# A change to a kernel

A Trainium2 kernel in raw Bass. Each change is traced through the code before it is run; then its result is given, and at the end why.

## The inputs

From the reference program:

~~~python
D_MODEL = 1024
BATCH = 1
SEQ = 2048
DEPTH = 2
DEC_BATCH = 8
DEC_SEQ = 8
PAST_LEN = 2048
PAGE_SIZE = 128
HEAD_DIM = 64
D_MIX = D_MODEL
H_SB = 6
H_DSA = 6
H_DSA_KV = 2
D_SB = H_SB * HEAD_DIM
D_DSA = H_DSA * HEAD_DIM
D_CONV = D_MIX - D_SB - D_DSA
D_DSA_KV = H_DSA_KV * HEAD_DIM
CONV_W = 3
N_IDX_HEADS = 8
IDX_DIM = 64
TOPK_MAX = 256
Q_BLOCK = 128
ROPE_THETA = 10000.0
LN_EPS = 1e-5
DN_ALPHA = (2 * DEPTH) ** 0.25
DN_BETA = (8 * DEPTH) ** -0.25
IN_SPLITS = (D_CONV, D_CONV, D_CONV, D_CONV,
             D_SB, D_SB, D_SB, D_SB,
             D_DSA, D_DSA_KV, D_DSA_KV, D_DSA,
             N_IDX_HEADS * IDX_DIM, IDX_DIM, N_IDX_HEADS)
D_IN = sum(IN_SPLITS)
kernel_name = 'hymba_conv_stickbreak_dsa_step'
_drawn_inputs = setup_inputs
def setup_inputs(seed: int = 0) -> dict:
    key = jax.random.key(seed)
    ks = jax.random.split(key, 12)
    n_pages = PAST_LEN // PAGE_SIZE
    n_used = DEC_BATCH * n_pages
    n_pool = n_used + n_used // 4
    f32 = jnp.float32
    x_prompt = jax.random.normal(ks[0], (BATCH, SEQ, D_MODEL), f32)
    x_sample = jax.random.normal(ks[1], (DEC_BATCH, DEC_SEQ, D_MODEL), f32)
    cache_sb_kv = jax.random.normal(ks[2], (DEPTH, n_pool, PAGE_SIZE, 2, H_SB, HEAD_DIM), f32)
    cache_dsa_kv = jax.random.normal(ks[3], (DEPTH, n_pool, PAGE_SIZE, 2, H_DSA_KV, HEAD_DIM), f32)
    cache_dsa_kidx = jax.random.normal(ks[4], (DEPTH, n_pool, PAGE_SIZE, IDX_DIM), f32)
    state_conv = jax.random.normal(ks[5], (DEPTH, DEC_BATCH, CONV_W - 1, D_CONV), f32)
    page_table = jax.random.permutation(ks[6], n_pool)[:n_used].reshape(DEC_BATCH, n_pages).astype(jnp.int32)
    w_in = jax.random.normal(ks[7], (DEPTH, D_MODEL, D_IN), f32) * D_MODEL ** -0.5
    conv_w = jax.random.normal(ks[8], (DEPTH, CONV_W, D_CONV), f32) * CONV_W ** -0.5
    w_out = jax.random.normal(ks[9], (DEPTH, D_MIX, D_MODEL), f32) * (D_MIX ** -0.5 * DN_BETA)
    ln_g = 1.0 + 0.02 * jax.random.normal(ks[10], (DEPTH, D_MODEL), f32)
    ln_b = 0.02 * jax.random.normal(ks[11], (DEPTH, D_MODEL), f32)
    return {'x_prompt': x_prompt, 'x_sample': x_sample,
            'cache_sb_kv': cache_sb_kv, 'cache_dsa_kv': cache_dsa_kv,
            'cache_dsa_kidx': cache_dsa_kidx, 'state_conv': state_conv,
            'page_table': page_table,
            'w_in': w_in, 'conv_w': conv_w, 'w_out': w_out, 'ln_g': ln_g, 'ln_b': ln_b}
def setup_inputs(seed=0):
    import zlib
    import numpy as np
    out = dict(_drawn_inputs(seed))
    spreads = {}
    factors = {'cache_dsa_kv': 3.023, 'cache_dsa_kidx': 3.227}
    for name, (base, spread) in spreads.items():
        noise = np.random.default_rng([zlib.crc32(name.encode()), seed]).standard_normal(out[name].shape)
        drawn = base * np.exp(spread * noise) if base else spread * noise
        out[name] = jnp.asarray(drawn.astype(out[name].dtype))
    for name, factor in factors.items():
        out[name] = (out[name] * factor).astype(out[name].dtype)
    return out
~~~

## The kernel

This version passes the check below. Parts that the changes do not touch are left out, as marked.

~~~python
from contextlib import ExitStack
import concourse.bass as bass
from concourse import mybir
ALU = mybir.AluOpType
ACT = mybir.ActivationFunctionType
F32 = mybir.dt.float32
I32 = mybir.dt.int32
AX_X = mybir.AxisListType.X
ds = bass.ds
P = 128
D = 1024
KC = D // P
DEPTH = 2
SEQ = 2048
NT = SEQ // P
NB, NQ = 8, 8
NS = NB * NQ
# ... lines 18 to 22 left out
TOPK = 256
# ... lines 24 to 34 left out
OUT_OF_REACH = -3.0e38
# ... lines 36 to 40 left out
NKEY = SEQ + NQ
SPG = NPG + 1
SC_OFF = [64 * t * (t + 1) for t in range(NT + 1)]
def build(nc, ins, outs):
# ... lines 45 to 53 left out
    SGD = nc.dram_tensor("stick_gateT", (384, SEQ), F32).ap()
# ... lines 55 to 59 left out
    SBD = nc.dram_tensor("sample_bias", (NS, NKEY), F32).ap()
# ... lines 61 to 69 left out
    with ctx:
        def raw_sem(name):
            return ctx.enter_context(nc.semaphore(name))
        credited, credit = [], {}
        def sem(name, ring=1):
            s = raw_sem(name)
            credited.append((s, ring))
            credit[s.name] = ring
            return s
        def sems(name, n):
            return [sem(f"{name}{i}") for i in range(n)]
        ident = ctx.enter_context(nc.sbuf_tensor("ident", [P, P], F32))
# ... lines 82 to 89 left out
        psum = ctx.enter_context(nc.psum_tensor("banks", [P, 8 * FREE], F32))
        bank = [psum[:, i * FREE:(i + 1) * FREE] for i in range(8)]
        def carver():
            at = [0]
            def carve(n):
                at[0] += n
                assert at[0] <= ARENA, at[0]
                return arena[:, at[0] - n:at[0]]
            return carve
        s_bar, s_near = raw_sem("barrier"), raw_sem("wait_passed")
        def at(s, count):
            return count + credit[s.name]
# ... lines 102 to 142 left out
        SCW, XTC = SC_OFF[NT], ROWS
        W_AT = SCW + NKEY + 1 + 96
        def scores_region(carve):
            sc, scs = carve(SCW), carve(NKEY + 1)[:, 0:NKEY]
            state = carve(96)
            return sc, scs, state
        carve = carver()
        sc, scs, sel_state = scores_region(carve)
        fbits, flip = (sel_state[:, 17 * k:17 * k + 17].bitcast(I32) for k in range(2))
        thr, cnt, need = (sel_state[:, 17 * k:17 * k + 17] for k in range(2, 5))
# ... lines 153 to 162 left out
        s_x = sems("x_loaded", 2)
        s_ff, s_fe = sems("transposed_in_psum", 2), sems("transposed_in_sbuf", 2)
        s_a1f, s_a1e = sem("index_columns_in_psum"), sem("index_columns_in_sbuf")
        s_rp, s_dup = sem("index_rope_steps"), sem("index_key_twice")
        s_ks = sems("index_rows_stored", 3)
# ... lines 168 to 189 left out
        def index_sync(sp, l):
# ... lines 191 to 193 left out
            for t in range(NT + 3):
                if t <= NT:
                    if t >= 2:
                        sp.wait_ge(s_ff[1], at(s_ff[1], l * NF + XFILL[t - 2] + 1))
                    sp.dma_start(xn[t % 2][0:rows_of(t), :], x_rows(l, t)).then_inc(s_x[t % 2], 16)
                if t >= 2:
# ... lines 200 to 204 left out
                    else:
                        sp.dma_start(s_ki_r[l], iqn[r][0:NS, 512:576]).then_inc(s_ks[r], 16)
                        sp.wait_ge(s_a1e, at(s_a1e, l * 17 + 17))
                        sp.dma_start(HS[:, IQ:IQ + 576], iqn[r][0:NS, 0:576]).then_inc(s_ks[r], 16)
                        sp.dma_start(HS[:, IW:DIN], iqn[r][0:NS, 640:648]).then_inc(s_ks[r], 16)
            for r in range(3):
                sp.wait_ge(s_ks[r], at(s_ks[r], 16 * (l + 1) * (KSTORES[r] + (KS_EXTRA if r == NT % 3 else 0))))
        def index_tensor(pe, l):
# ... lines 213 to 223 left out
            for s in range(NT + 3):
# ... lines 225 to 238 left out
                if 1 <= s <= NT:
# ... lines 240 to 248 left out
                    nc.tensor.transpose(bank[3][:, 0:P], r[:, 512:640], ident[:]).then_inc(s_ff[1], 1)
# ... lines 250 to 261 left out
        def index_scalar(act, l):
            def take_x(t):
                f = l * NF + XFILL[t]
                for j in range(2):
                    act.wait_ge(s_ff[j], at(s_ff[j], f + 1))
                    nc.scalar.copy(xT[:, 4 * j:4 * j + 4, t * P:t * P + rows_of(t)],
                                   bank[2 + j].rearrange("p (c t) -> p c t", c=4)[:, :, 0:rows_of(t)]).then_inc(s_fe[j], 1)
            take_x(0)
            i = 0
            for s in range(NT + 3):
# ... lines 272 to 285 left out
                if 1 <= s <= NT:
# ... lines 287 to 291 left out
                    nc.scalar.copy(iqT[t % 2], bank[2].rearrange("p (c q) -> p c q", c=4)).then_inc(s_fe[0], 1)
                    act.wait_ge(s_ff[1], at(s_ff[1], f + 1))
                    nc.scalar.copy(ikT[:, t * P:(t + 1) * P], bank[3][:, 0:P]).then_inc(s_fe[1], 1)
# ... lines 295 to 322 left out
        def rope(engine, queue, v, r, cosb, sinb, step, before):
            a, b = v[:, :, 0:32], v[:, :, 32:64]
            engine.tensor_tensor(r[:, 0], a, cosb, ALU.mult).then_inc(step, 1)
            engine.tensor_tensor(r[:, 1], b, sinb, ALU.mult).then_inc(step, 1)
            engine.tensor_tensor(r[:, 2], b, cosb, ALU.mult).then_inc(step, 1)
            engine.tensor_tensor(r[:, 3], a, sinb, ALU.mult).then_inc(step, 1)
            queue.wait_ge(step, at(step, before + 4))
            engine.tensor_tensor(a, r[:, 0], r[:, 1], ALU.subtract).then_inc(step, 1)
            engine.tensor_tensor(b, r[:, 2], r[:, 3], ALU.add).then_inc(step, 1)
# ... lines 332 to 356 left out
        carve = carver()
        sc, scs, sel_state = scores_region(carve)
# ... lines 359 to 366 left out
        s_xk, s_xq = sems("x_keys_loaded", 2), sems("x_query_loaded", 2)
        s_xtf, s_xte2 = sems("x_keysT_in_psum", 2), sems("x_keysT_in_sbuf", 2)
# ... lines 369 to 387 left out
        def sindex_sync(sp, l):
            def load(b, u):
# ... lines 390 to 398 left out
                sp.dma_start(xq[u][0:NS, :], HS[ds(r0, NQ), IQ:IK].rearrange("q (h d) -> h q d", h=HIDX)).then_inc(s_xq[u], 16)
                sp.dma_start(xw[u][0:NS, 0:1], HS[ds(r0, NQ), IW:DIN].rearrange("q h -> h q"),
                             allow_slow_non_contiguous=True).then_inc(s_xq[u], 16)
# ... lines 402 to 419 left out
            sp.dma_start(scs[0:NS, :], SCD[:, :]).then_inc(s_xld, 16)
            sp.wait_ge(s_xld, at(s_xld, 16 * (l + 1)))
            sp.sem_inc(s_near, 1)
        def sindex_tensor(pe, l):
            def body(b, u, i):
# ... lines 425 to 427 left out
                for j in range(-(-SPG // 4)):
                    pe.wait_ge(s_xte2[j % 2], at(s_xte2[j % 2], XU[j % 2] * n + j // 2))
                    pe.sem_inc(s_near, 1)
                    for q in range(4 * j, min(SPG, 4 * j + 4)):
                        k = nc.tensor.transpose(bank[j % 2][0:HD, (q % 4) * P:(q % 4 + 1) * P], xk[u][:, q, :], ident[:])
# ... lines 433 to 436 left out
                nc.tensor.transpose(bank[2][0:HD, 0:NS], xq[u][0:NS, :], ident[0:NS, 0:NS]).then_inc(s_xqf, 1)
# ... lines 438 to 441 left out
                for c in range(NX + 1):
                    if c < NX:
# ... lines 444 to 446 left out
                        nc.tensor.matmul(bank[3 + c % 2][0:NS, 0:e - a], xqT[0:HD, :], xkT[0:HD, a:e],
                                         start=True, stop=True).then_inc(s_xz, 1)
                    if c > 0:
# ... lines 450 to 453 left out
                        nc.tensor.matmul(bank[5 + (c - 1) % 2][0:NQ, 0:e - a], xsel[0:NS, :], xr[(c - 1) % 2][0:NS, 0:e - a],
                                         start=True, stop=True).then_inc(s_xo, 1)
            by_pairs(pe, body)
        def sindex_scalar(act, l):
            def body(b, u, i):
                n = l * NB + b
                for j in range(-(-SPG // 4)):
                    w = (min(SPG, 4 * j + 4) - 4 * j) * P
                    act.wait_ge(s_xtf[j % 2], at(s_xtf[j % 2], XU[j % 2] * n + j // 2 + 1))
                    nc.scalar.copy(xkT[0:HD, j * FREE:j * FREE + w], bank[j % 2][0:HD, 0:w]).then_inc(s_xte2[j % 2], 1)
                act.wait_ge(s_xqf, at(s_xqf, n + 1))
                nc.scalar.copy(xqT[0:HD, :], bank[2][0:HD, 0:NS]).then_inc(s_xqe, 1)
                if not (isinstance(b, int) and b == NB - 1):
                    sample_keys_load(act, l, b + 1, 1 - u, HALF)
                for c, (a, e) in enumerate(XCH):
# ... lines 469 to 473 left out
                    nc.scalar.activation(xr[c % 2][0:NS, 0:e - a], bank[3 + c % 2][0:NS, 0:e - a], ACT.Relu).then_inc(s_xrl, 1)
            sample_keys_load(act, l, 0, 0, HALF)
            by_pairs(act, body)
        def sindex_vector(dve, l):
            def body(b, u, i):
# ... lines 479 to 482 left out
                nc.vector.tensor_scalar(xsel[0:NS, :], hsel[:], xw[u][0:NS, 0:1], None, ALU.mult).then_inc(s_xsel, 1)
                dve.wait_ge(s_xst, at(s_xst, 16 * n))
                for c, (a, e) in enumerate(XCH):
# ... lines 486 to 488 left out
        def sindex_gpsimd(pool, l):
            for u in range(2):
                nc.gpsimd.memset(xk[u][:, NPG, :], 0.0).then_inc(s_xm0, 1)
            with pool.Fori(0, NB) as b:
# ... lines 493 to 495 left out
                v = xs_row[0:NQ, SEQ:NKEY]
                nc.gpsimd.affine_select(out=v, in_=v, compare_op=ALU.is_ge, fill=OUT_OF_REACH, base=0,
                                        pattern=[[-1, NQ]], channel_multiplier=1).then_inc(s_xm, 1)
        carve = carver()
        sc, scs, sel_state = scores_region(carve)
        carve(KC * XTC)
        cs = carve(17 * HD).rearrange("p (t d) -> p t d", t=17)
        W2 = [carve(KC * FREE).rearrange("p (c n) -> p c n", c=KC) for _ in range(2)]
        NHB = 4
# ... lines 505 to 511 stand in the diff
        CHUNKS = ("sk", "c0", "c1", "dq", "dkv", "sv", "sq", "sg", "dg")
        WD = {"sk": 384, "c0": 512, "c1": 512, "dq": 384, "dkv": 256, "sv": 384, "sq": 384, "sg": 384, "dg": 384}
        COL = {"sk": SK, "dq": DQ, "dkv": DK, "sv": SV, "sq": SQ, "sg": SG, "dg": DG}
        PERM = ("dq", "dg")
        PUNITS = []
        for name in CHUNKS:
# ... lines 518 to 525 left out
        TRU = [i for i, (name, kind, t, _) in enumerate(PUNITS) if name in NTB and t < NT]
# ... lines 527 to 544 left out
        for i in range(NPU):
            PSTEPS.append(PSTEPS[-1] + pool_steps(i))
            PSTORED.append([n + (i % NHB == k) * unit_stores(i) for k, n in enumerate(PSTORED[-1])])
# ... lines 548 to 550 left out
        W2USES = [sum(w_loads(name) for name in CHUNKS[v::2]) for v in range(2)]
        s_w2 = sems("w_chunk_loaded", 2)
        s_cw, s_pcv = sem("conv_weights_loaded"), sem("conv_state_stored")
        s_pm, s_pe, s_pp = sem("h_in_psum"), sem("h_in_sbuf", 4), sem("h_pool_steps")
        s_hs = sems("h_stored", NHB)
        s_tp, s_te2, s_ts = sem("rows_transposed"), sem("rowsT_in_sbuf", 2), sems("rowsT_stored", 2)
        s_bit, s_cnt = sem("bit_steps"), sem("scores_counted", 2)
# ... lines 558 to 563 stand in the diff
        def scores(t):
            return scs[0:NS, :] if t == NT else sc[:, SC_OFF[t]:SC_OFF[t + 1]]
        def project_sync(sp, l):
            def load_w(c):
                name = CHUNKS[c]
                if c >= 2:
# ... lines 570 to 576 left out
                elif name in ("c0", "c1"):
                    for j, col in enumerate((CC, CH, CB, CG)):
# ... lines 579 to 584 left out
            for b in range(2):
                sp.dma_start(cwT[:, b, :], conv_w[l].rearrange("k c -> c k")[b * P:(b + 1) * P, :],
                             allow_slow_non_contiguous=True).then_inc(s_cw, 16)
            def store(i):
# ... lines 589 to 598 left out
                if kind == "F":
                    toks = slice(t * FREE, (t + 1) * FREE)
                    if name in ("c0", "c1"):
                        f = P * (name == "c1")
                        sp.dma_start(YTD[f:f + P, toks], h).then_inc(st, 16)
                        if t == 3:
                            sp.dma_start(p_conv[l, 0, :, f:f + P].rearrange("k c -> c k"), ub[1][:, FREE:FREE + 2],
                                         allow_slow_non_contiguous=True).then_inc(s_pcv, 16)
                    else:
                        dst = {"sq": QTD, "sg": SGD, "dg": DGD}[name]
                        sp.dma_start(dst[j * P:(j + 1) * P, toks], h).then_inc(st, 16)
                elif name in ("c0", "c1"):
                    f = P * (name == "c1")
                    sp.dma_start(US[l, :, 2:2 + NQ, f:f + P], h[0:NS, 0:P]).then_inc(st, 16)
                    sp.dma_start(HS[:, CB + f:CB + f + P], h[0:NS, 2 * P:3 * P]).then_inc(st, 16)
                elif name in ("sk", "sv"):
# ... lines 615 to 617 left out
                    else:
                        sp.dma_start(s_sb_r[l, :, a:a + 384], h[0:NS, 0:384]).then_inc(st, 16)
                elif name == "dkv":
                    if t < NT:
                        sp.dma_start(p_dsa_r[l, r0:r0 + P, :], h[:, 0:256]).then_inc(st, 16)
                    else:
                        sp.dma_start(s_dsa_r[l], h[0:NS, 0:256]).then_inc(st, 16)
                elif name in PERM and t == NT:
                    v = h[0:NS, 0:384].rearrange("p (c g d) -> p c g d", c=3, g=2)
# ... lines 627 to 629 left out
                elif t == NT:
                    sp.dma_start(HS[:, COL[name]:COL[name] + 384], h[0:NS, 0:384]).then_inc(st, 16)
            for i in range(NPU + TLAG):
# ... lines 633 to 638 left out
                if i - TLAG in TRU:
                    n = TRU.index(i - TLAG)
                    name, kind, t, _ = PUNITS[i - TLAG]
# ... lines 642 to 650 left out
        def project_tensor(pe, l):
            for i in range(NPU + TLAG):
                if i < NPU:
                    name, kind, t, j = PUNITS[i]
                    c = CHUNKS.index(name)
                    if i == UFIRST[name]:
                        loads = sum(w_loads(CHUNKS[e]) for e in range(c % 2, c + 1, 2))
                        pe.wait_ge(s_w2[c % 2], at(s_w2[c % 2], 16 * (l * W2USES[c % 2] + loads)))
# ... lines 659 to 678 left out
        def project_scalar(act, l):
            for i in range(NPU + TLAG):
                if i < NPU:
# ... lines 682 to 697 left out
                    elif name in ("c0", "c1") and kind == "T":
                        nc.scalar.copy(h[0:r, 0:384], b[0:r, 0:384])
                        nc.scalar.activation(h[0:r, 384:512], b[0:r, 384:512], ACT.Silu).then_inc(s_pe, 1)
                    else:
                        nc.scalar.copy(h[0:r, 0:w], b[0:r, 0:w]).then_inc(s_pe, 1)
                if i - TLAG in TRU:
# ... lines 704 to 707 left out
                    nc.scalar.copy(tb[n % 2][:, 0:w], bank[4 + n % 2][:, 0:w]).then_inc(s_te2, 1)
        def project_gpsimd(pool, l):
            pool.wait_ge(s_cw, at(s_cw, 32 * (l + 1)))
            for i in range(NPU):
# ... lines 712 to 714 left out
                r = P if kind == "F" else rows_of(t)
# ... lines 716 to 724 left out
                elif kind == "T":
                    nc.gpsimd.tensor_tensor(h[0:r, 0:P], h[0:r, 0:P], h[0:r, P:2 * P], ALU.mult).then_inc(s_pp, 1)
                    nc.gpsimd.tensor_tensor(h[0:r, 2 * P:3 * P], h[0:r, 2 * P:3 * P], h[0:r, 3 * P:4 * P], ALU.mult).then_inc(s_pp, 1)
                else:
# ... lines 729 to 736 left out
                    nc.gpsimd.tensor_tensor(u[:, 2:FREE + 2], hc, hh, ALU.mult).then_inc(s_pp, 1)
# ... lines 738 to 742 left out
                    nc.gpsimd.tensor_scalar(hc, u[:, 2:FREE + 2], cwT[:, b, 2:3], None, ALU.mult).then_inc(s_pp, 1)
                    n += 1
                    for k in (1, 0):
                        pool.wait_ge(s_pp, at(s_pp, n))
                        nc.gpsimd.tensor_scalar(rC_flat[:, 0:FREE], u[:, k:FREE + k], cwT[:, b, k:k + 1], None, ALU.mult).then_inc(s_pp, 1)
                        n += 1
                        pool.wait_ge(s_pp, at(s_pp, n))
                        nc.gpsimd.tensor_tensor(hc, hc, rC_flat[:, 0:FREE], ALU.add).then_inc(s_pp, 1)
                        n += 1
                    for x in (hcb, hcg):
                        pool.wait_ge(s_pp, at(s_pp, n))
                        nc.gpsimd.tensor_tensor(hc, hc, x, ALU.mult).then_inc(s_pp, 1)
                        n += 1
        def count(dve, t, n, out):
            r, v = rows_of(t), scores(t)
            dve.wait_ge(s_cnt, at(s_cnt, n - 1))
            nc.vector.tensor_scalar(out[0:r, 0:v.shape[-1]], v, thr[0:r, t:t + 1], 0.0,
                                    ALU.is_ge, ALU.add, accum_out=cnt[0:r, t:t + 1]).then_inc(s_cnt, 1)
        NCOUNT = (NBIT + 1) * NSEL
        NSTEP = 3 + 3 * NBIT
        def select_vector(dve, l):
            b0, n = l * NSTEP, l * (NCOUNT + NSEL)
            nc.vector.memset(cnt, 0.0).then_inc(s_bit, 1)
            nc.vector.memset(thr, 0.0).then_inc(s_bit, 1)
            dve.wait_ge(s_bit, at(s_bit, b0 + 2))
            for j, t in enumerate(SELTILES):
                count(dve, t, n + j, dummy[j % 2])
            dve.wait_ge(s_cnt, at(s_cnt, n + NSEL))
            nc.vector.tensor_scalar(fbits, cnt, TOPK - 0.5, -1.0, ALU.is_lt, ALU.mult).then_inc(s_bit, 1)
            dve.wait_ge(s_bit, at(s_bit, b0 + 3))
            nc.vector.tensor_scalar(thr.bitcast(I32), fbits, 1 << 30, None, ALU.bitwise_xor).then_inc(s_bit, 1)
            for k in range(NBIT):
                b = NBIT - 1 - k
                n += NSEL
                dve.wait_ge(s_bit, at(s_bit, b0 + 4 + 3 * k))
                for j, t in enumerate(SELTILES):
                    count(dve, t, n + j, dummy[j % 2])
                dve.wait_ge(s_cnt, at(s_cnt, n + NSEL))
                nc.vector.tensor_scalar(flip, cnt, TOPK - 0.5, float(1 << b), ALU.is_ge, ALU.mult).then_inc(s_bit, 1)
                dve.wait_ge(s_bit, at(s_bit, b0 + 5 + 3 * k))
                if b:
                    nc.vector.scalar_tensor_tensor(thr.bitcast(I32), flip, 1 << (b - 1), fbits, ALU.bitwise_xor,
                                                   ALU.bitwise_xor).then_inc(s_bit, 1)
                    nc.vector.tensor_tensor(fbits, fbits, flip, ALU.bitwise_xor).then_inc(s_bit, 1)
                    dve.wait_ge(s_bit, at(s_bit, b0 + 7 + 3 * k))
# ... lines 788 to 811 stand in the diff
        s_bt, s_bc, s_bv = sem("productsT_in_psum", 3), sem("productsT_in_sbuf", 1), sem("products_applied", 2)
        s_by = sem("stick_y_gated", 2)
        TL, VL, GL = 2, 3, 4
        def chunk_width(i):
            p, t, c = SUNITS[i]
            return width(t, c)
        def diagonal(i):
            p, t, c = SUNITS[i]
            return c == t // 4
# ... lines 821 to 827 stand in the diff
                if p >= 2:
                    sp.wait_ge(s_bv, at(s_bv, l * NSU + (p - 1) * SPAIR))
                    sp.wait_ge(s_by, at(s_by, l * 48 + (p - 1) * NT))
                rows = slice(p * P, (p + 1) * P)
# ... lines 832 to 843 stand in the diff
                sp.wait_ge(s_by, at(s_by, l * 48 + 4 * (g + 1)))
                sp.dma_start(YTD[256 + p * P:256 + (p + 1) * P, q * FREE:(q + 1) * FREE], byo[g % 2]).then_inc(s_bys[g % 2], 16)
                if g == 3:
# ... lines 847 to 857 stand in the diff
                if n < NSU:
                    p, t, c = SUNITS[n]
# ... lines 860 to 866 stand in the diff
                        k = nc.tensor.matmul(bank[2 * (n % 2) + h][:, FREE - w:FREE], bQT[u][a:a + HD, t * P:(t + 1) * P],
                                             bKT[u][a:a + HD, c * FREE:c * FREE + w], start=True, stop=True)
                    k.then_inc(s_bz, 1)
                if 0 <= n - TL < NSU:
                    m = n - TL
# ... lines 872 to 877 stand in the diff
                    k.then_inc(s_bt, 1)
                if 0 <= n - VL:
                    m = n - VL
                    p, t, c = SUNITS[m]
                    w = chunk_width(m)
                    g = 16 * p + t
                    pe.wait_ge(s_bc, at(s_bc, L0 + m + 1))
                    if diagonal(m):
                        pe.wait_ge(s_bd, at(s_bd, 6 * l + (3, 4, 6)[p]))
                        pe.wait_ge(s_by, at(s_by, l * 48 + g - 1))
                    for b in range(w // P):
                        kt = 4 * c + b
                        for h in range(2):
                            a = h * HD
                            k = nc.tensor.matmul(bank[6 + g % 2][a:a + HD, 0:P], bdV[p % 2][:, kt, a:a + HD], stayT[m % 2][:, h, b * P:(b + 1) * P],
                                                 start=(diagonal(m) and b == 0), stop=(c == 0 and b == w // P - 1), skip_group_check=True)
                    k.then_inc(s_bv, 1)
        def stick_scalar(act, l):
            L0 = l * NSU
            for n in range(NSU + TL):
                if n < NSU:
                    w = chunk_width(n)
                    z = 2 * (n % 2) * FREE
                    act.wait_ge(s_bz, at(s_bz, L0 + n + 1))
                    act.wait_ge(s_bs1, at(s_bs1, 2 * (L0 + n - 2)))
# ... lines 903 to 908 stand in the diff
                    act.wait_ge(s_bt, at(s_bt, L0 + m + 1))
                    act.wait_ge(s_bv, at(s_bv, L0 + m - 1))
                    nc.scalar.copy(stayT[m % 2][:, :, 0:w], psum[:, 4 * FREE:6 * FREE].rearrange("p (h k) -> p h k", h=2)[:, :, 0:w]).then_inc(s_bc, 1)
        def stick_gpsimd(pool, l):
            L0 = l * NSU
            for u in range(3):
                nc.gpsimd.memset(keep[u][:, :, FREE:FREE + 1], 1.0).then_inc(s_b1, 1)
            for u in range(2):
# ... lines 917 to 923 stand in the diff
                nc.gpsimd.tensor_tensor(bdV[u], bdV[u], bV[u], ALU.subtract).then_inc(s_bd, 1)
            for n in range(NSU):
                if n % SPAIR == SPAIR - 2 and n // SPAIR + 1 < NPAIR:
                    differences(n // SPAIR + 1)
                if diagonal(n):
                    v = keep[n % 3][:, :, FREE - P:FREE]
                    pool.wait_ge(s_bk, at(s_bk, L0 + n + 1))
                    nc.gpsimd.affine_select(out=v, in_=v, compare_op=ALU.is_ge, fill=1.0, base=-1,
# ... lines 932 to 965 stand in the diff
            for n in range(NSU + GL):
                if n < NSU:
                    p, t, c = SUNITS[n]
                    a = FREE - chunk_width(n)
                    dve.wait_ge(s_bk, at(s_bk, L0 + n + 1))
                    if diagonal(n):
                        dve.wait_ge(s_bm, at(s_bm, l * DIAGS[NSU] + DIAGS[n + 1]))
                    dve.wait_ge(s_bt, at(s_bt, L0 + n - 2))
                    for h in range(2):
                        first = 1.0
                        if not diagonal(n):
                            b = FREE - chunk_width(n - 1)
                            dve.wait_ge(s_bs1, at(s_bs1, 2 * (L0 + n - 1) + h + 1))
# ... lines 979 to 994 stand in the diff
        dkT = carve(SEQ)
        dvn = carve(SEQ).rearrange("p (t c) -> p t c", t=NT)
        dqT, dgT = ([carve(3 * FREE).rearrange("p (c q) -> p c q", c=3) for _ in range(2)] for _ in range(2))
        dyo = [carve(3 * FREE).rearrange("p (c q) -> p c q", c=3) for _ in range(2)]
        lg = [carve(2 * SEQ).rearrange("p (g k) -> p g k", g=2) for _ in range(4)]
        pT = [carve(1024).rearrange("p (g k) -> p g k", g=2) for _ in range(2)]
        mx = [carve(8).rearrange("p (g k) -> p g k", g=2) for _ in range(2)]
        nm = [carve(2) for _ in range(2)]
        rs, ri = ([carve(2) for _ in range(4)] for _ in range(2))
        DJOBS = [(t, c) for t in range(NT) for c in range(3)]
        NDJ = len(DJOBS)
        DUNITS = [(e, k) for e, (t, c) in enumerate(DJOBS) for k in range(t // 4 + 1)]
# ... lines 1007 to 1009 left out
        s_dq, s_dys = sems("d_queries_loaded", 2), sems("d_y_stored", 2)
# ... lines 1011 to 1035 left out
        def sparse_tensor(pe, l):
            U0, J0 = l * NDU, l * NDJ
            pe.wait_ge(s_dk, at(s_dk, 16 * (l + 1)))
            for e in range(NDJ + DL):
# ... lines 1040 to 1042 left out
                for x in range(max(len(ks), len(js) + (f >= 0))):
# ... lines 1044 to 1056 left out
                    if x < len(js):
# ... lines 1058 to 1061 left out
                        for g in range(2):
                            for b in range(w // P):
                                k = nc.tensor.transpose(bank[4 + g][:, b * P:(b + 1) * P], lg[f % 4][:, g, x * FREE + b * P:x * FREE + (b + 1) * P], ident[:])
# ... lines 1065 to 1081 left out
        def sparse_scalar(act, l):
            U0, J0 = l * NDU, l * NDJ
            for e in range(NDJ + DL):
                f = e - DL
                if f >= 0:
                    for x in range(DFIRST[f + 1] - DFIRST[f]):
# ... lines 1088 to 1091 left out
                        nc.scalar.copy(pT[i % 2][:, :, 0:w], psum[:, 4 * FREE:6 * FREE].rearrange("p (h k) -> p h k", h=2)[:, :, 0:w]).then_inc(s_dc, 1)
                if e < NDJ:
                    w = (DJOBS[e][0] + 1) * P
                    act.wait_ge(s_dx, at(s_dx, J0 + e + 1))
                    for g in range(2):
                        nc.scalar.activation(lg[e % 4][:, g, 0:w], lg[e % 4][:, g, 0:w], ACT.Exp, bias=nm[e % 2][:, g:g + 1],
                                             accum_out=rs[e % 4][:, g:g + 1]).then_inc(s_de, 1)
        def sparse_gpsimd(pool, l):
            J0 = l * NDJ
            for e in range(NDJ):
                w = (DJOBS[e][0] + 1) * P
                pool.wait_ge(s_dr, at(s_dr, J0 + e + 1))
                for g in range(2):
                    nc.gpsimd.tensor_scalar(lg[e % 4][:, g, 0:w], lg[e % 4][:, g, 0:w], ri[e % 4][:, g:g + 1], None, ALU.mult).then_inc(s_dn, 1)
        def sparse_vector(dve, l):
            U0, J0 = l * NDU, l * NDJ
            for e in range(NDJ + DL + 1):
                if e < NDJ:
# ... lines 1110 to 1113 left out
                    for i in range(DFIRST[e], DFIRST[e + 1]):
# ... lines 1115 to 1117 left out
                        for g in range(2):
                            nc.vector.tensor_tensor_reduce(lg[e % 4][:, g, x * FREE:x * FREE + w], bank[2 * (i % 2) + g][:, 0:w],
                                                           sc[:, SC_OFF[t] + x * FREE:SC_OFF[t] + x * FREE + w],
                                                           1.0, OUT_OF_REACH, ALU.add, ALU.max, accum_out=mx[e % 2][:, g, x:x + 1]).then_inc(s_db, 1)
# ... lines 1122 to 1124 left out
                    nc.vector.tensor_scalar(nm[e % 2], nm[e % 2], -1.0, None, ALU.mult).then_inc(s_dx, 1)
# ... lines 1126 to 1130 left out
                if e >= DL + 1:
# ... lines 1132 to 1137 left out
                    nc.vector.tensor_tensor(dyo[q % 2][:, c, t % 4 * P:(t % 4 + 1) * P], bank[6 + f % 2][:, 0:P],
                                            dgT[q % 2][:, c, t % 4 * P:(t % 4 + 1) * P], ALU.mult).then_inc(s_dy, 1)
        carve = carver()
# ... lines 1141 to 1153 left out
        s_akv, s_aq = sems("a_pages_loaded", 2), sems("a_rows_loaded", 2)
        NKV, NAQ = 2 * SPG, 18
        s_aqf, s_aqe = sem("a_qT_in_psum"), sem("a_qT_in_sbuf")
        s_akf, s_ake = sems("a_kT_in_psum", 2), sems("a_kT_in_sbuf", 2)
# ... lines 1158 to 1161 left out
        s_arf, s_are = sems("a_ring_filled", 2), sems("a_ring_read", 2)
# ... lines 1163 to 1169 left out
        def sattn_sync(sp, l):
            def load(b, u):
# ... lines 1172 to 1182 left out
                for h in range(HSB):
                    rows = slice(h * NQ, (h + 1) * NQ)
                    a, g = h % 2 * HD, h // 3 * HD
                    sp.dma_start(aq[u][rows, a:a + HD], HS[ds(r0, NQ), SQ + h * HD:SQ + (h + 1) * HD]).then_inc(s_aq[u], 16)
                    sp.dma_start(aq2[u][rows, g:g + HD], HS[ds(r0, NQ), DQ + h * HD:DQ + (h + 1) * HD]).then_inc(s_aq[u], 16)
                    sp.dma_start(abias[u][rows, :], SBD[ds(b * NQ, NQ), :]).then_inc(s_aq[u], 16)
            def store(b):
# ... lines 1190 to 1192 left out
                for h in range(HSB):
                    rows = slice(h * NQ, (h + 1) * NQ)
                    g = h // 3 * HD
                    sp.dma_start(YS[ds(b * NQ, NQ), h * HD:(h + 1) * HD], ayb[rows, h * HD:(h + 1) * HD]).then_inc(s_ays, 16)
                    sp.dma_start(YS[ds(b * NQ, NQ), 384 + h * HD:384 + (h + 1) * HD], ayc[rows, g:g + HD]).then_inc(s_ays, 16)
# ... lines 1198 to 1218 left out
        def sattn_tensor(pe, l):
            def body(b, u, i):
# ... lines 1221 to 1226 left out
                nc.tensor.transpose(bank[0][:, HQ:2 * HQ], aq2[u][0:HQ, :], ident[0:HQ, 0:HQ]).then_inc(s_aqf, 1)
# ... lines 1228 to 1287 left out
        def sattn_scalar(act, l):
            def body(b, u, i):
                n = l * NB + b
                act.wait_ge(s_aqf, at(s_aqf, n + 1))
                nc.scalar.copy(aqT, bank[0][:, 0:2 * HQ]).then_inc(s_aqe, 1)
                for j in range(0, SPG, 2):
# ... lines 1294 to 1296 left out
                    nc.scalar.copy(aKT[0], bank[1][:, 0:384]).then_inc(s_ake[0], 1)
# ... lines 1298 to 1303 left out
                for i_ in range(5):
# ... lines 1305 to 1307 left out
                    nc.scalar.copy(adkT[:, i_ * FREE:i_ * FREE + w], bank[6 + r][:, 0:w]).then_inc(s_are[r], 1)
# ... lines 1309 to 1316 left out
                nc.scalar.activation(alg[0:HQ, 0:NKEY], alg[0:HQ, 0:NKEY], ACT.Exp, bias=anm[0:HQ], accum_out=ars[0:HQ]).then_inc(s_ap, 1)
                for i_ in range(2):
                    w = (min(SPG, 9 * i_ + 9) - 9 * i_) * HQ
                    act.wait_ge(s_arf[i_], at(s_arf[i_], n * 6 + 6))
                    nc.scalar.copy(apT[:, i_ * 9 * HQ:i_ * 9 * HQ + w], bank[6 + i_][:, 0:w]).then_inc(s_are[i_], 1)
            by_two(act, body)
        def sattn_vector(dve, l):
            def body(b, u, i):
# ... lines 1325 to 1337 left out
                nc.vector.tensor_tensor(v, v, newmask[:], ALU.mult).then_inc(s_asm, 1)
                for j in range(NPG - 1, -1, -1):
                    dve.wait_ge(s_asm, at(s_asm, n * (NPG + 1) + NPG - j))
                    nc.vector.tensor_tensor(asum[:, j * HQ:(j + 1) * HQ], asum[:, (j + 1) * HQ:(j + 2) * HQ],
                                            asp[:, (j + 1) * HQ:(j + 2) * HQ], ALU.add).then_inc(s_asm, 1)
# ... lines 1343 to 1365 left out
        carve = carver()
# ... lines 1367 to 1514 left out
        def _(sp):
# ... lines 1516 to 1532 left out
        def _(pe):
# ... lines 1534 to 1549 left out
        def _(act):
# ... lines 1551 to 1569 left out
        def _(dve):
# ... lines 1571 to 1587 left out
        def _(pool):
# ... lines 1589 to 1628 left out
    for i, shape in enumerate(OUTS):
# ... lines 1630 to 1633 left out
~~~

## The check

Each version is built for the chip and then run in the instruction-level simulator with its race detector on. The run must end, and the outputs must be finite and agree with the reference within bounds. A version can fail by a data race, a semaphore race, a deadlock, NaN or inf, wrong values, a read of memory that it has not written, or a refusal by the build. The simulator fills memory that was never written with NaN and refuses most reads of bytes that still belong to an earlier tile. The race detector takes semaphore waits and drains, with what follows from them, as order. Queue order serves between TensorE's matmuls and transposes, except in the row-tile case below; on another engine it does not order a compute instruction's write after an earlier compute instruction's read, whatever the distance. It also counts as data races, when nothing orders them, two engines on one PSUM bank and 32-partition quadrant, reads included; two matmuls from different row tiles of one tiling mode into one bank and quadrant; and two Pool instructions in which different Q7 cores both read or both write the same 16 partitions, the cores being counted from each operand's start partition. A wait on an engine's compute instruction covers its earlier compute instructions. Most reads of SBUF or PSUM bytes last written under another tensor's name are refused, padding included.

## Change 1, to the kernel above

~~~diff
--- before.py
+++ after.py
@@ -505,7 +505,10 @@
         hb = [carve(FREE) for _ in range(NHB)]
         rC_flat = carve(768)
         rC = rC_flat.rearrange("p (a h d) -> p a h d", a=4, h=6)
-        dummy = [carve(516).bitcast(mybir.dt.uint8) for _ in range(2)]
+        junk = carve(1032)
+        dummy = [junk[:, 516 * v:516 * v + 516].bitcast(mybir.dt.uint8) for v in range(2)]
+        eqb, cum = junk.bitcast(mybir.dt.bfloat16), carve(1030).bitcast(mybir.dt.uint16)
+        s_sel = sem("select_steps")
         tb = [carve(384) for _ in range(2)]
         ub = [carve(FREE + 2) for _ in range(2)]
         cwT = carve(6).rearrange("p (b k) -> p b k", b=2)
@@ -558,6 +561,7 @@
         SELTILES = list(range(2, NT + 1))
         NSEL = len(SELTILES)
         NBIT = 31
+        NSTAT = 1 + 5 * NSEL
         TLAG = 2
         def rows_of(t):
             return NS if t == NT else P
@@ -788,24 +792,44 @@
                 else:
                     nc.vector.tensor_tensor(thr.bitcast(I32), fbits, flip, ALU.bitwise_xor).then_inc(s_bit, 1)
                     dve.wait_ge(s_bit, at(s_bit, b0 + 6 + 3 * k))
+            n0, b = l * (NCOUNT + NSEL) + NCOUNT, l * NSTAT
+            for j, t in enumerate(SELTILES):
+                r, v = rows_of(t), scores(t)
+                dve.wait_ge(s_cnt, at(s_cnt, n0 + j - 1))
+                nc.vector.tensor_scalar(dummy[j % 2][0:r, 0:v.shape[-1]], v, thr[0:r, t:t + 1], 0.0,
+                                        ALU.is_gt, ALU.add, accum_out=cnt[0:r, t:t + 1]).then_inc(s_cnt, 1)
+            dve.wait_ge(s_cnt, at(s_cnt, n0 + NSEL))
+            nc.vector.tensor_scalar(need, cnt, -1.0, float(TOPK), ALU.mult, ALU.add).then_inc(s_sel, 1)
+            for j, t in enumerate(SELTILES):
+                r, v = rows_of(t), scores(t)
+                e, c = eqb[0:r, 0:v.shape[-1]], cum[0:r, 0:v.shape[-1]]
+                dve.wait_ge(s_sel, at(s_sel, b + 1 + 5 * j))
+                nc.vector.tensor_scalar(e, v, thr[0:r, t:t + 1], None, ALU.is_equal).then_inc(s_sel, 1)
+                dve.wait_ge(s_sel, at(s_sel, b + 2 + 5 * j))
+                nc.vector.tensor_tensor_scan(c, e, e, 0.0, ALU.add, ALU.max).then_inc(s_sel, 1)
+                dve.wait_ge(s_sel, at(s_sel, b + 3 + 5 * j))
+                nc.vector.scalar_tensor_tensor(e, c, need[0:r, t:t + 1], e, ALU.is_gt, ALU.mult).then_inc(s_sel, 1)
+                dve.wait_ge(s_sel, at(s_sel, b + 4 + 5 * j))
+                nc.vector.scalar_tensor_tensor(v, v, thr[0:r, t:t + 1], e, ALU.is_ge, ALU.subtract).then_inc(s_sel, 1)
+                dve.wait_ge(s_sel, at(s_sel, b + 5 + 5 * j))
+                nc.vector.tensor_scalar(v, v, 1.0, -OUT_OF_REACH, ALU.subtract, ALU.mult).then_inc(s_sel, 1)
         carve = carver()
         sc, scs, sel_state = scores_region(carve)
-        eqb, cum = carve(NKEY // 2 + 2).bitcast(mybir.dt.bfloat16), carve(NKEY + 1)
         bQT, bKT, bSG = ([carve(SEQ) for _ in range(2)] for _ in range(3))
         bV, bdV = ([carve(SEQ).rearrange("p (t c) -> p t c", t=NT) for _ in range(2)] for _ in range(2))
-        bVl = [carve(NT) for _ in range(2)]
+        bVl = [carve(P)[0:NT, :] for _ in range(2)]
+        bVlT = [carve(NT) for _ in range(2)]
         keep, stay = ([carve(2 * 513).rearrange("p (h k) -> p h k", h=2) for _ in range(3)] for _ in range(2))
         stayT = [carve(1024).rearrange("p (h k) -> p h k", h=2) for _ in range(2)]
         byo = [carve(FREE) for _ in range(2)]
-        s_sel, s_bs = sem("select_steps"), sem("sample_bias_stored")
-        NSTAT = 1 + 5 * NSEL
-        EVERY = 2
         NPAIR = HSB // 2
         SUNITS = [(p, t, c) for p in range(NPAIR) for t in range(NT) for c in range(t // 4, -1, -1)]
         NSU = len(SUNITS)
         SPAIR = NSU // NPAIR
         SLAST = {16 * p + t: SUNITS.index((p, t, 0)) for p in range(NPAIR) for t in range(NT)}
-        s_bl, s_bys = sems("stick_pair_loaded", 2), sems("stick_y_stored", 2)
+        s_bl, s_bvl, s_bgl = sems("stick_qk_loaded", 2), sems("stick_values_loaded", 2), sems("stick_gate_loaded", 2)
+        s_bys, s_bs = sems("stick_y_stored", 2), sem("sample_bias_stored")
+        s_blt, s_blc = sem("last_values_in_psum"), sem("last_values_in_sbuf")
         s_bz, s_bk, s_bm = sem("stick_z_in_psum"), sem("keep_ready", 2), sem("keep_masked")
         s_bs1, s_bd = sem("stick_scanned", 6), sem("value_steps_ready")
         s_b1 = sem("carry_column_set")
@@ -821,7 +845,7 @@
         DIAGS = [0]
         for i in range(NSU):
             DIAGS.append(DIAGS[-1] + diagonal(i))
-        PLOADS = [14, 7]
+        PUSES = (2, 1)
         def stick_sync(sp, l):
             def load(p):
                 u = p % 2
@@ -832,12 +856,13 @@
                 sp.dma_start(bKT[u], KTD[rows, :]).then_inc(s_bl[u], 16)
                 sp.dma_start(bQT[u], QTD[rows, :]).then_inc(s_bl[u], 16)
                 v = p_sb_r[l, :, 384 + p * P:384 + (p + 1) * P].rearrange("(t p) c -> p t c", p=P)
-                sp.dma_start(bV[u], v).then_inc(s_bl[u], 16)
-                sp.dma_start(bdV[u][1:P, :, :], v[0:P - 1, :, :]).then_inc(s_bl[u], 16)
-                sp.dma_start(bdV[u][0:1, 1:NT, :], v[P - 1:P, 0:NT - 1, :]).then_inc(s_bl[u], 16)
-                sp.dma_start(bVl[u], v[P - 1, :, :].rearrange("t c -> c t"), allow_slow_non_contiguous=True).then_inc(s_bl[u], 16)
-                sp.dma_start(bSG[u], SGD[rows, :]).then_inc(s_bl[u], 16)
+                sp.dma_start(bVl[u], v[P - 1, :, :]).then_inc(s_bvl[u], 16)
+                sp.dma_start(bV[u], v).then_inc(s_bvl[u], 16)
+                sp.dma_start(bdV[u][1:P, :, :], v[0:P - 1, :, :]).then_inc(s_bvl[u], 16)
+                sp.dma_start(bdV[u][0:1, 1:NT, :], v[P - 1:P, 0:NT - 1, :]).then_inc(s_bvl[u], 16)
+                sp.dma_start(bSG[u], SGD[rows, :]).then_inc(s_bgl[u], 16)
             load(0)
+            sp.dma_start(SBD[:, :], scs[0:NS, :]).then_inc(s_bs, 16)
             load(1)
             for g in range(4 * NPAIR):
                 p, q = g // 4, g % 4
@@ -847,11 +872,9 @@
                     load(2)
             for u in range(2):
                 sp.wait_ge(s_bys[u], at(s_bys[u], 96 * (l + 1)))
-            sp.wait_ge(s_sel, at(s_sel, NSTAT * (l + 1)))
-            sp.dma_start(SBD[:, :], scs[0:NS, :]).then_inc(s_bs, 16)
             sp.wait_ge(s_bs, at(s_bs, 16 * (l + 1)))
-        def pair_loaded(l, p):
-            return 16 * (l * PLOADS[p % 2] + 7 * (p // 2 + 1))
+        def pair_loaded(l, p, loads):
+            return 16 * loads * (l * PUSES[p % 2] + p // 2 + 1)
         def stick_tensor(pe, l):
             L0 = l * NSU
             for n in range(NSU + VL):
@@ -860,7 +883,7 @@
                     w = chunk_width(n)
                     u = p % 2
                     if n % SPAIR == 0:
-                        pe.wait_ge(s_bl[u], at(s_bl[u], pair_loaded(l, p)))
+                        pe.wait_ge(s_bl[u], at(s_bl[u], pair_loaded(l, p, 2)))
                     pe.wait_ge(s_bk, at(s_bk, L0 + n - 1))
                     for h in range(2):
                         a = h * HD
@@ -872,6 +895,10 @@
                     w = chunk_width(m)
                     pe.wait_ge(s_bs1, at(s_bs1, 2 * (L0 + m + 1)))
                     pe.wait_ge(s_bc, at(s_bc, L0 + m))
+                    if n < NSU and n % SPAIR == 2:
+                        pe.wait_ge(s_bvl[u], at(s_bvl[u], pair_loaded(l, p, 4)))
+                        nc.tensor.transpose(bank[4][:, 0:NT], bVl[u], ident[0:NT, 0:NT]).then_inc(s_blt, 1)
+                        pe.wait_ge(s_blc, at(s_blc, 3 * l + n // SPAIR + 1))
                     for h in range(2):
                         for b in range(w // P):
                             k = nc.tensor.transpose(bank[4 + h][:, b * P:(b + 1) * P], stay[m % 3][:, h, FREE - w + b * P:FREE - w + (b + 1) * P], ident[:])
@@ -903,6 +930,12 @@
                     nc.scalar.activation(keep[n % 3][:, :, FREE - w:FREE],
                                          psum[:, z:z + 1024].rearrange("p (h k) -> p h k", h=2)[:, :, FREE - w:FREE],
                                          ACT.Sigmoid, scale=-1.0).then_inc(s_bk, 1)
+                if n < NSU and n % SPAIR == 2:
+                    p = n // SPAIR
+                    act.wait_ge(s_blt, at(s_blt, 3 * l + p + 1))
+                    if p == 2:
+                        act.wait_ge(s_by, at(s_by, l * 48 + NT))
+                    nc.scalar.copy(bVlT[p % 2], bank[4][:, 0:NT]).then_inc(s_blc, 1)
                 if 0 <= n - TL:
                     m = n - TL
                     w = chunk_width(m)
@@ -917,7 +950,7 @@
                 nc.gpsimd.memset(bdV[u][0:1, 0, :], 0.0).then_inc(s_bd, 1)
             def differences(p):
                 u = p % 2
-                pool.wait_ge(s_bl[u], at(s_bl[u], pair_loaded(l, p)))
+                pool.wait_ge(s_bvl[u], at(s_bvl[u], pair_loaded(l, p, 4)))
                 if p == 2:
                     nc.gpsimd.memset(bdV[u][0:1, 0, :], 0.0).then_inc(s_bd, 1)
                 pool.wait_ge(s_bd, at(s_bd, 6 * l + (5 if p == 2 else 2)))
@@ -932,34 +965,6 @@
                                             pattern=[[0, 2], [-1, P]], channel_multiplier=1).then_inc(s_bm, 1)
                 if n == 0:
                     differences(0)
-        def select_end(dve, l, part):
-            n0, b0 = l * (NCOUNT + NSEL) + NCOUNT, l * NSTAT
-            if part < NSEL:
-                t = SELTILES[part]
-                r, v = rows_of(t), scores(t)
-                dve.wait_ge(s_cnt, at(s_cnt, n0 + part - 1))
-                nc.vector.tensor_scalar((eqb, cum)[part % 2][0:r, 0:v.shape[-1]], v, thr[0:r, t:t + 1], 0.0,
-                                        ALU.is_gt, ALU.add, accum_out=cnt[0:r, t:t + 1]).then_inc(s_cnt, 1)
-            elif part == NSEL:
-                dve.wait_ge(s_cnt, at(s_cnt, n0 + NSEL))
-                nc.vector.tensor_scalar(need, cnt, -1.0, float(TOPK), ALU.mult, ALU.add).then_inc(s_sel, 1)
-            else:
-                j, second = (part - NSEL - 1) // 2, (part - NSEL - 1) % 2
-                t = SELTILES[j]
-                r, v, b = rows_of(t), scores(t), b0 + 1 + 5 * j
-                e, c = eqb[0:r, 0:v.shape[-1]], cum[0:r, 0:v.shape[-1]]
-                if not second:
-                    dve.wait_ge(s_sel, at(s_sel, b))
-                    nc.vector.tensor_scalar(e, v, thr[0:r, t:t + 1], None, ALU.is_equal).then_inc(s_sel, 1)
-                    dve.wait_ge(s_sel, at(s_sel, b + 1))
-                    nc.vector.tensor_tensor_scan(c, e, e, 0.0, ALU.add, ALU.max).then_inc(s_sel, 1)
-                else:
-                    dve.wait_ge(s_sel, at(s_sel, b + 2))
-                    nc.vector.scalar_tensor_tensor(e, c, need[0:r, t:t + 1], e, ALU.is_gt, ALU.mult).then_inc(s_sel, 1)
-                    dve.wait_ge(s_sel, at(s_sel, b + 3))
-                    nc.vector.scalar_tensor_tensor(v, v, thr[0:r, t:t + 1], e, ALU.is_ge, ALU.subtract).then_inc(s_sel, 1)
-                    dve.wait_ge(s_sel, at(s_sel, b + 4))
-                    nc.vector.tensor_scalar(v, v, 1.0, -OUT_OF_REACH, ALU.subtract, ALU.mult).then_inc(s_sel, 1)
         def stick_vector(dve, l):
             L0 = l * NSU
             dve.wait_ge(s_b1, at(s_b1, 3 * (l + 1)))
@@ -979,16 +984,15 @@
                             first = stay[(n - 1) % 3][:, h, b:b + 1]
                         k = keep[n % 3][:, h, a:FREE + 1][:, ::-1]
                         nc.vector.tensor_tensor_scan(stay[n % 3][:, h, a:FREE + 1][:, ::-1], k, k, first, ALU.mult, ALU.min).then_inc(s_bs1, 1)
-                    if n % EVERY == 0 and n // EVERY < 3 * NSEL + 1:
-                        select_end(dve, l, n // EVERY)
                 if n >= GL and SUNITS[n - GL][2] == 0:
                     m = n - GL
                     p, t, c = SUNITS[m]
                     g = 16 * p + t
                     dve.wait_ge(s_bv, at(s_bv, L0 + m + 1))
-                    dve.wait_ge(s_bl[p % 2], at(s_bl[p % 2], pair_loaded(l, p)))
+                    dve.wait_ge(s_bgl[p % 2], at(s_bgl[p % 2], pair_loaded(l, p, 1)))
+                    dve.wait_ge(s_blc, at(s_blc, 3 * l + p + 1))
                     dve.wait_ge(s_bys[g // 4 % 2], at(s_bys[g // 4 % 2], 16 * (l * 6 + g // 8)))
-                    nc.vector.scalar_tensor_tensor(byo[g // 4 % 2][:, t % 4 * P:(t % 4 + 1) * P], bank[6 + g % 2][:, 0:P], bVl[p % 2][:, t:t + 1],
+                    nc.vector.scalar_tensor_tensor(byo[g // 4 % 2][:, t % 4 * P:(t % 4 + 1) * P], bank[6 + g % 2][:, 0:P], bVlT[p % 2][:, t:t + 1],
                                                    bSG[p % 2][:, t * P:(t + 1) * P], ALU.add, ALU.mult).then_inc(s_by, 1)
         carve = carver()
         sc = carve(SC_OFF[NT])
~~~

### Trace

1. The hunks, in order.
- Projection carve: `junk` (1032 words) holds both `dummy` halves and `eqb` (bf16); `cum` is 1030 words as uint16; `s_sel` moves here.
- `NSTAT` moves up, unchanged.
- `select_vector` gains the tail of the selection (`s_cnt`, `s_sel`, `cnt`, `need`, `sc`, `scs`). Stick carve: `bVl` becomes [16,128], `bVlT` is new; new semaphores `s_bvl`, `s_bgl`, `s_blt`, `s_blc`.
- `PLOADS` becomes `PUSES = (2, 1)`.
- `load(p)`: 2 DMAs on `s_bl`, 4 on `s_bvl`, 1 on `s_bgl`; the `SBD` store moves after `load(0)`.
- The `s_sel` wait before the store is removed; `pair_loaded` takes `loads`.
- `stick_tensor`: `s_bl` count; a transpose of `bVl[u]` into `bank[4][:, 0:16]`.
- `stick_scalar`: a copy from `bank[4]` to `bVlT`.
- `differences` waits on `s_bvl`.
- `select_end` and its call are removed; the gate waits on `s_bgl` and `s_blc` and reads `bVlT`.

2. Sizes. NKEY = 2056. `dummy[v]` holds 2064 uint8, `eqb` 2064 bf16, `cum` 2060 uint16; each covers 2056. Running counts reach 2056 at most, exact in uint16. The projection carve grows by 1030 words (4120 bytes). The stick carve drops 1030 + 2057 words and adds 256. ARENA and the projection total are left out, so the sum cannot be formed.

3. The `at` credit. `at(s, count)` adds the ring: 1 for `s_sel`, `s_blt`, `s_blc` and `sems`, 2 for `s_cnt`. A wait for `count` means `count` real increments if the semaphore starts at its ring value; the priming lines are left out.

4. Counts in the select tail. NSEL = 15, NCOUNT = 480, n0 = 495·l + 480. At l=0, j=0 waits 479, j=14 waits 493, and `need` waits 495 = 480 + 15. The next layer starts at 495. Is `thr` ready for j=0? The loop's last branch waits `s_bit` at b0+6+90 = b0+96 = NSTEP, the final xor. From j=2 on `dummy[j % 2]` was last written two counts back, which n0+j−1 covers; for j=0 and j=1 the loop's last wait, `at(s_cnt, n + NSEL)`, covers it.

5. `eqb` aliases `dummy`: can `is_equal` overwrite bytes a count still writes? It waits `s_sel` at b+1, from `need`, which waited for all 495 counts. The five steps wait b+1+5j to b+5+5j; j=14 ends at b+76 = NSTAT. Step j+1 rewrites `e` and `c` only after b+6+5j, the last step of j, which covers the earlier readers. All are views of `arena`, so no foreign name is read. `e` and `c` are written before they are read, and the scan's two SBUF inputs both start at partition 0.

6. The `SBD` store lost `sp.wait_ge(s_sel, ...)`. `scs` is now finished in `select_vector`, in the projection phase. The stick carve overlays `W2` and `hb`, and `load(0)` as printed has no wait for p < 2, while the passing `stick_gpsimd` wrote `keep[u]` without a wait on projection readers. The phase boundary therefore carries an all-engine order (`s_bar`); its lines are left out. That order also covers `scs`, and the new `cum` against the earlier phase. The final wait on `s_bs` stays, 16 per layer.

7. `pair_loaded`. Slot 0 is used by p=0,2 and slot 1 by p=1. For `s_bl`, l=0: 32, 32, 64; l=1: p=0 gives 32·3 = 96, p=1 gives 64. For `s_bvl`: 64, 64, 128. For `s_bgl`: 16, 16, 32. Every wait is the full total of a group. Could pair 2's increments meet pair 0's wait? `load(2)` follows `s_bv` at SPAIR = 40 and `s_by` at 16. `s_bv` follows the TensorE waits and `differences(0)` through `s_bd`; `s_by` follows the `s_bgl` wait. Each wait is passed before the slot reloads.

8. Bank 4 before the new transpose. It fires at n = 2, 42, 82 with m = 0, 40, 80, and p, u come from `SUNITS[n]`: pairs 0, 1, 2. For m = 40 and 80 the last reader of bank 4 is the `stayT` copy of m−1; `pe.wait_ge(s_bc, L0 + m)` precedes the transpose and covers it; for m = 0 the last reader is in an earlier phase, behind the phase boundary of step 6. The ScalarE copy waits `s_blt` at 3l+p+1, and TensorE waits `s_blc` at the same count before the `stay` transposes overwrite bank 4. No two engines share the bank at once. Shapes: input [16,128], identity [16,16], output [128,16] fp32, which is the form of the `sindex_tensor` transpose. `bVlT[c, t]` equals the old rearranged `bVl`. Row tiles: earlier bank 4 writes are covered through `s_bt` and `s_bc`, later ones through `s_blc`.

9. Deadlock around the handshake? TensorE at n=42 has issued z(42), then needs `s_bs1` for m=40, `s_bc` 40 and `s_bvl[1]`. ScalarE gives `s_bc` 40 in trip 41 (copy of m=39, after `s_bv` 38, issued in TensorE trip 40). In trip 42 it runs sigmoid(42) after `s_bz` 43 and `s_bs1` 2·40, then waits `s_blt`. VectorE reaches scan 40 after gates up to m=35, all of pair 0, needing `s_blc` 1 only. The first gate of pair 1 (m=40) is at n=44, after TensorE trip 42. For pair 2, z(80) needs `load(2)`, issued after the store g=3 with `s_by` 16, given at VectorE n=43. The ScalarE wait on `s_by` 16 is met by then. The trips close without a cycle.

10. Reuse of `bVlT` and `bVl`. `bVlT[0]` is rewritten at p=2 after `s_by` at 48l+16, the last gate of pair 0. `bVlT[1]` is written once per layer. `bVl[0]` is reloaded after `s_bv` at 40, a TensorE matmul later than the n=2 transpose, and a wait covers earlier instructions. The gate reads `bSG` after `s_bgl` and `bVlT` after `s_blc` 3l+p+1.

11. `differences(p)` reads `bV` and `bdV`, both on `s_bvl`; the DMA writes of `bdV` skip the memset element [0, 0]. The value matmuls still wait on `s_bd`. The removed `select_end` held only `s_cnt` and `s_sel` waits, which no scan or gate depended on.

12. Weighing. No printed line gives a race, a miscount or a cycle. The riskiest new access is the transpose into `bank[4][:, 0:NT]`, closed before by `pe.wait_ge(s_bc, at(s_bc, L0 + m))` and after by `pe.wait_ge(s_blc, ...)`. The open points, arena room for 1030 more words, the semaphore priming and the phase barrier, lie in lines left out. The forecast is a pass.

Verdict before the run: it passes the check (chance of passing: 77 in 100).

### Result

The version passed the check.

## Why change 1 passed

A near version failed with a data race:

~~~text
PsumBankConflict: PSUM bank conflict (core 0): Activation READ(banks) and the earlier PE WRITE(banks) both use PSUM bank 7, partitions 0-31, and nothing orders them: the earlier instruction is PE instruction #2889 and engine Activation is only synchronized with PE instructions through #2880.
Prior Instruction I-10697 :  PE Matmult out=[dt.float32@banks_set+3584:[[4096, 64], [1, 128]]] in=[dt.float32@arena_set+47893:[[52500, 128], [1, 128]], dt.float32@arena_set+36329:[[52500, 128], [1, 64]]] start_tensor_calc=False stop_tensor_calc=True tile_size=(128, 64) tile_position=(0, 0) 
[cut]
~~~

From that version to this one:

~~~diff
--- before.py
+++ after.py
@@ -891,7 +891,4 @@
                                              bKT[u][a:a + HD, c * FREE:c * FREE + w], start=True, stop=True)
                     k.then_inc(s_bz, 1)
-                if n < NSU and n % SPAIR == 2:
-                    pe.wait_ge(s_bvl[u], at(s_bvl[u], pair_loaded(l, p, 4)))
-                    nc.tensor.transpose(bank[7][:, 256:256 + NT], bVl[u], ident[0:NT, 0:NT]).then_inc(s_blt, 1)
                 if 0 <= n - TL < NSU:
                     m = n - TL
@@ -899,4 +896,8 @@
                     pe.wait_ge(s_bs1, at(s_bs1, 2 * (L0 + m + 1)))
                     pe.wait_ge(s_bc, at(s_bc, L0 + m))
+                    if n < NSU and n % SPAIR == 2:
+                        pe.wait_ge(s_bvl[u], at(s_bvl[u], pair_loaded(l, p, 4)))
+                        nc.tensor.transpose(bank[4][:, 0:NT], bVl[u], ident[0:NT, 0:NT]).then_inc(s_blt, 1)
+                        pe.wait_ge(s_blc, at(s_blc, 3 * l + n // SPAIR + 1))
                     for h in range(2):
                         for b in range(w // P):
@@ -935,5 +936,5 @@
                     if p == 2:
                         act.wait_ge(s_by, at(s_by, l * 48 + NT))
-                    nc.scalar.copy(bVlT[p % 2], bank[7][:, 256:256 + NT]).then_inc(s_blc, 1)
+                    nc.scalar.copy(bVlT[p % 2], bank[4][:, 0:NT]).then_inc(s_blc, 1)
                 if 0 <= n - TL:
                     m = n - TL
~~~

The most exposed addition is the round trip of `bVl[u]` through PSUM. The deciding rule is on the Trainium skill page "PSUM — Partial Sum Buffer": two engines on one bank and quadrant collide even at disjoint columns, so the guard goes by bank, not by address.

The near version transposed into `bank[7][:, 256:256 + NT]`. The value matmuls write `bank[6 + g % 2][a:a + HD, 0:P]`, which is bank 7 for odd g; the message's prior instruction I-10697 has that form (offset 3584 = 7·512, 64 partitions, 128 columns). At n = 42, m = n − VL = 39 gives p = 0, t = 15, g = 15: bank 7, issued after the transpose in the same trip. `s_blt` orders the ScalarE copy after the transpose only, not against those later matmuls. The message names no trip, but its operands fit this one: by the stick carve, 36329 is `bdV[0][:, 3, 0:HD]` and 47893 is `stayT[1][:, 0, 3 * P:4 * P]`, and `stop_tensor_calc=True` marks the last block of c = 0. That is the b = 3, h = 0 matmul of m = 39.

This version uses `bank[4][:, 0:NT]` and holds it on both sides. `pe.wait_ge(s_bc, at(s_bc, L0 + m))` puts the transpose after the `stayT` copy of m − 1. `pe.wait_ge(s_blc, at(s_blc, 3 * l + n // SPAIR + 1))` keeps the `stay` transposes out until the copy to `bVlT` has ended. No run of bank 4 without the `s_blc` wait is shown. The pass is the simulator's; the chip was not run.

The trace in hindsight. Step 8 decided it: it named the `s_bc` wait before the new transpose and the `s_blc` wait after it. The counts of steps 2, 4, 5 and 7 recount correctly.

Step 9 holds as well: the 38th increment of `s_bv` comes from m = 37, issued in TensorE trip 37 + VL = 40. 

Steps 2, 3 and 6 rested on left-out lines: ARENA, the semaphore priming and the phase barrier. The result settles all three for the simulator: the 1030 extra words fit, and the `SBD` store is ordered after the last write of `scs` without the `s_sel` wait.

To carry over. When a change borrows PSUM space for an extra transpose and copy, list every other engine access to that whole bank and quadrant, not only to those columns. Check for one wait before the new write and one that holds the bank's next TensorE write until the copy has finished.
